# Handover from the expert-input phase to the expert-output phase: the last ScalarE trip peeled from its loop, and the first gate-weight matmuls re-placed on TensorE

A Trainium2 kernel in raw Bass, reviewed for correctness before it was run.

## The reference

~~~python
import math
import jax, jax.numpy as jnp
from jax import lax
import numpy as np
D_MODEL = 1024
BATCH = 1
SEQ = 256
DEPTH = 1
NSA_HEADS = 8
NSA_KV_GROUPS = 2
NSA_REP = NSA_HEADS // NSA_KV_GROUPS
NSA_DH = 64
CMP_LEN = 32
CMP_STRIDE = 16
CMP_HIDDEN = 256
SLC_BLOCK = 64
SLC_TOP_N = 16
WINDOW = 512
NSA_Q_CHUNK = 64
MLA_HEADS = 8
MLA_Q_RANK = 256
MLA_KV_RANK = 128
MLA_NOPE = 64
MLA_ROPE = 32
MLA_V = 64
MLA_Q_BLOCK = 128
ROPE_THETA = 10000.0
T5_BUCKETS = 32
T5_MAX_DIST = 128
PEER_HEADS = 8
PEER_N_KEYS = 128
PEER_N_EXPERTS = PEER_N_KEYS * PEER_N_KEYS
PEER_KEY_DIM = 128
PEER_TOPK = 16
PEER_TOKEN_CHUNK = 128
NORM_EPS = 1e-6
MASK_VALUE = -1e30
FORCE_BONUS = 1e4
NSA_Q_COLS = NSA_HEADS * NSA_DH
NSA_KV_COLS = 6 * NSA_KV_GROUPS * NSA_DH
NSA_GATE_COLS = 3 * NSA_HEADS
MERGE_GATE_COLS = 2 * D_MODEL
IN_SPLITS = (NSA_Q_COLS, NSA_KV_COLS, NSA_GATE_COLS, MLA_Q_RANK, MLA_KV_RANK, MLA_ROPE, MERGE_GATE_COLS)
IN_COLS = sum(IN_SPLITS)
kernel_name = "hybrid_nsa_mla_peer_layer"
def rmsnorm(x, g):
    xf = x.astype(jnp.float32)
    y = xf * lax.rsqrt(jnp.mean(xf * xf, axis=-1, keepdims=True) + NORM_EPS)
    return y.astype(x.dtype) * g
def masked_softmax(logits, mask, axis):
    logits = jnp.where(mask, logits.astype(jnp.float32), MASK_VALUE)
    m = jnp.max(logits, axis=axis, keepdims=True)
    e = jnp.exp(logits - m) * mask
    return e / jnp.maximum(jnp.sum(e, axis=axis, keepdims=True), 1e-30)
def t5_bucket(n):
    n = jnp.maximum(n, 0)
    max_exact = T5_BUCKETS // 2
    ratio = jnp.maximum(n, max_exact).astype(jnp.float32) / max_exact
    large = max_exact + (jnp.log(ratio) / math.log(T5_MAX_DIST / max_exact)
                         * (T5_BUCKETS - max_exact)).astype(jnp.int32)
    large = jnp.minimum(large, T5_BUCKETS - 1)
    return jnp.where(n < max_exact, n, large)
def split_cols(a, sizes):
    offsets = np.cumsum(np.array(sizes))[:-1].tolist()
    return jnp.split(a, offsets, axis=-1)
def apply_rope(x, cos, sin):
    half = x.shape[-1] // 2
    x1, x2 = x[..., :half], x[..., half:]
    return jnp.concatenate([x1 * cos - x2 * sin, x2 * cos + x1 * sin], axis=-1)
def nsa_mixer(q, kv, gate_logits, t5_bias, cmp_pos_k, cmp_pos_v,
              cmp_k_w1, cmp_k_w2, cmp_v_w1, cmp_v_w2):
    B, S, _ = q.shape
    G, R, Dh = NSA_KV_GROUPS, NSA_REP, NSA_DH
    scale = Dh ** -0.5
    q = q.reshape(B, S, G, R, Dh)
    kv = kv.reshape(B, S, 6, G, Dh)
    k_cr, v_cr, k_slc, v_slc, k_win, v_win = [kv[:, :, i] for i in range(6)]
    t5_gr = t5_bias.reshape(T5_BUCKETS, G, R)
    pos = jnp.arange(S, dtype=jnp.int32)
    NC = (S - CMP_LEN) // CMP_STRIDE + 1
    cmp_start = jnp.arange(NC, dtype=jnp.int32) * CMP_STRIDE
    cmp_tok = cmp_start[:, None] + jnp.arange(CMP_LEN, dtype=jnp.int32)[None, :]
    def compress(src, pos_emb, w1, w2):
        blk = src[:, cmp_tok] + pos_emb[None, None, :, None, :]
        blk = blk.transpose(0, 1, 3, 2, 4).reshape(B, NC, G, CMP_LEN * Dh)
        return jax.nn.gelu(blk @ w1, approximate=False) @ w2
    k_c = compress(k_cr, cmp_pos_k, cmp_k_w1, cmp_k_w2)
    v_c = compress(v_cr, cmp_pos_v, cmp_v_w1, cmp_v_w2)
    cmp_end = cmp_start + CMP_LEN - 1
    dist_c = pos[:, None] - cmp_end[None, :]
    mask_c = dist_c >= 0
    bias_c = t5_gr[t5_bucket(dist_c)].transpose(2, 3, 0, 1)
    logit_c = jnp.einsum('bsgrd,bcgd->bgrsc', q, k_c).astype(jnp.float32) * scale + bias_c
    p_c = masked_softmax(logit_c, mask_c, -1)
    o_cmp = jnp.einsum('bgrsc,bcgd->bsgrd', p_c.astype(v_c.dtype), v_c)
    NB = S // SLC_BLOCK
    blk_start = jnp.arange(NB, dtype=jnp.int32) * SLC_BLOCK
    overlap = ((cmp_start[:, None] < blk_start[None, :] + SLC_BLOCK)
               & (cmp_start[:, None] + CMP_LEN > blk_start[None, :])).astype(jnp.float32)
    imp = jnp.einsum('bgrsc,cn->bgsn', p_c, overlap)
    cur = pos // SLC_BLOCK
    j = jnp.arange(NB, dtype=jnp.int32)
    forced = (j[None, :] == 0) | (j[None, :] == cur[:, None]) | (j[None, :] == cur[:, None] - 1)
    future = blk_start[None, :] > pos[:, None]
    score = jnp.where(future, -1.0, jnp.where(forced, FORCE_BONUS, imp))
    top_n = min(SLC_TOP_N, NB)
    _, sel_idx = lax.top_k(score, top_n)
    k_sb = k_slc.reshape(B, NB, SLC_BLOCK, G, Dh).transpose(0, 3, 1, 2, 4)
    v_sb = v_slc.reshape(B, NB, SLC_BLOCK, G, Dh).transpose(0, 3, 1, 2, 4)
    k_wp = jnp.pad(k_win, ((0, 0), (WINDOW, 0), (0, 0), (0, 0)))
    v_wp = jnp.pad(v_win, ((0, 0), (WINDOW, 0), (0, 0), (0, 0)))
    C = NSA_Q_CHUNK
    NQ = S // C
    q_ch = q.reshape(B, NQ, C, G, R, Dh).transpose(1, 0, 2, 3, 4, 5)
    idx_ch = sel_idx.reshape(B, G, NQ, C, top_n).transpose(2, 0, 1, 3, 4)
    b_ix = jnp.arange(B)[:, None, None, None]
    g_ix = jnp.arange(G)[None, :, None, None]
    g_ix5 = jnp.arange(G)[None, :, None, None, None]
    def chunk_fn(args):
        c, qc, idx = args
        t = c * C + jnp.arange(C, dtype=jnp.int32)
        ks = k_sb[b_ix, g_ix, idx]
        vs = v_sb[b_ix, g_ix, idx]
        kpos = idx[..., None] * SLC_BLOCK + jnp.arange(SLC_BLOCK, dtype=jnp.int32)
        d_s = t[None, None, :, None, None] - kpos
        bias_s = jnp.moveaxis(t5_gr[t5_bucket(d_s), g_ix5], -1, 2)
        logit_s = jnp.einsum('bcgrd,bgcnkd->bgrcnk', qc, ks).astype(jnp.float32) * scale + bias_s
        p_s = masked_softmax(logit_s, (d_s >= 0)[:, :, None], (-2, -1))
        o_s = jnp.einsum('bgrcnk,bgcnkd->bcgrd', p_s.astype(vs.dtype), vs)
        kw = lax.dynamic_slice_in_dim(k_wp, c * C, WINDOW + C, axis=1)
        vw = lax.dynamic_slice_in_dim(v_wp, c * C, WINDOW + C, axis=1)
        wpos = c * C - WINDOW + jnp.arange(WINDOW + C, dtype=jnp.int32)
        d_w = t[:, None] - wpos[None, :]
        mask_w = (d_w >= 0) & (d_w < WINDOW) & (wpos[None, :] >= 0)
        bias_w = t5_gr[t5_bucket(d_w)].transpose(2, 3, 0, 1)
        logit_w = jnp.einsum('bcgrd,bkgd->bgrck', qc, kw).astype(jnp.float32) * scale + bias_w
        p_w = masked_softmax(logit_w, mask_w, -1)
        o_w = jnp.einsum('bgrck,bkgd->bcgrd', p_w.astype(vw.dtype), vw)
        return o_s, o_w
    o_slc, o_win = lax.map(chunk_fn, (jnp.arange(NQ, dtype=jnp.int32), q_ch, idx_ch))
    o_slc = o_slc.transpose(1, 0, 2, 3, 4, 5).reshape(B, S, G, R, Dh)
    o_win = o_win.transpose(1, 0, 2, 3, 4, 5).reshape(B, S, G, R, Dh)
    gate = jax.nn.sigmoid(gate_logits.astype(jnp.float32)).astype(q.dtype).reshape(B, S, G, R, 3)
    o = gate[..., 0:1] * o_cmp + gate[..., 1:2] * o_slc + gate[..., 2:3] * o_win
    return o.reshape(B, S, NSA_HEADS * Dh)
def mla_mixer(c_q_raw, c_kv_raw, k_rope_raw, q_norm_g, kv_norm_g, w_uq, w_ukv):
    B, S, _ = c_q_raw.shape
    H = MLA_HEADS
    q = (rmsnorm(c_q_raw, q_norm_g) @ w_uq).reshape(B, S, H, MLA_NOPE + MLA_ROPE)
    q_nope, q_rope = q[..., :MLA_NOPE], q[..., MLA_NOPE:]
    kv = (rmsnorm(c_kv_raw, kv_norm_g) @ w_ukv).reshape(B, S, H, MLA_NOPE + MLA_V)
    k_nope, v = kv[..., :MLA_NOPE], kv[..., MLA_NOPE:]
    inv_freq = ROPE_THETA ** (-jnp.arange(0, MLA_ROPE, 2, dtype=jnp.float32) / MLA_ROPE)
    ang = jnp.arange(S, dtype=jnp.float32)[:, None] * inv_freq[None, :]
    cos, sin = jnp.cos(ang).astype(q.dtype), jnp.sin(ang).astype(q.dtype)
    q_rope = apply_rope(q_rope, cos[None, :, None, :], sin[None, :, None, :])
    k_rope = apply_rope(k_rope_raw, cos[None], sin[None])
    scale = (MLA_NOPE + MLA_ROPE) ** -0.5
    QB = MLA_Q_BLOCK
    NQ = S // QB
    qn_b = q_nope.reshape(B, NQ, QB, H, MLA_NOPE).transpose(1, 0, 2, 3, 4)
    qr_b = q_rope.reshape(B, NQ, QB, H, MLA_ROPE).transpose(1, 0, 2, 3, 4)
    kpos = jnp.arange(S, dtype=jnp.int32)
    def block_fn(args):
        c, qn, qr = args
        t = c * QB + jnp.arange(QB, dtype=jnp.int32)
        logits = (jnp.einsum('bqhd,bkhd->bhqk', qn, k_nope)
                  + jnp.einsum('bqhd,bkd->bhqk', qr, k_rope)).astype(jnp.float32) * scale
        p = masked_softmax(logits, kpos[None, :] <= t[:, None], -1)
        return jnp.einsum('bhqk,bkhd->bqhd', p.astype(v.dtype), v)
    o = lax.map(block_fn, (jnp.arange(NQ, dtype=jnp.int32), qn_b, qr_b))
    return o.transpose(1, 0, 2, 3, 4).reshape(B, S, H * MLA_V)
def peer_ffn(xn, w_query, sub_keys, u, v):
    B, S, D = xn.shape
    T = B * S
    H, K = PEER_HEADS, PEER_TOPK
    xt = xn.reshape(T, D)
    q = (xt @ w_query).reshape(T, H, 2, PEER_KEY_DIM // 2)
    s = jnp.einsum('thpd,hpkd->thpk', q, sub_keys).astype(jnp.float32)
    s_top, i_top = lax.top_k(s, K)
    cand = s_top[:, :, 0, :, None] + s_top[:, :, 1, None, :]
    cand_idx = i_top[:, :, 0, :, None] * PEER_N_KEYS + i_top[:, :, 1, None, :]
    best, pick = lax.top_k(cand.reshape(T, H, K * K), K)
    expert = jnp.take_along_axis(cand_idx.reshape(T, H, K * K), pick, axis=-1)
    g = jax.nn.softmax(best, axis=-1)
    C = PEER_TOKEN_CHUNK
    NT = T // C
    def chunk_fn(args):
        xc, ec, gc = args
        ue = u[ec]
        ve = v[ec]
        a = jax.nn.gelu(jnp.einsum('chkd,cd->chk', ue, xc).astype(jnp.float32), approximate=False)
        return jnp.einsum('chk,chkd->cd', (gc * a).astype(ve.dtype), ve)
    y = lax.map(chunk_fn, (xt.reshape(NT, C, D), expert.reshape(NT, C, H, K), g.reshape(NT, C, H, K)))
    return y.reshape(B, S, D)
def setup_inputs(seed: int = 0) -> dict:
    key = jax.random.key(seed)
    ks = jax.random.split(key, 23)
    L = DEPTH
    def nrm(k, shape, scale):
        return jax.random.normal(k, shape, jnp.float32) * scale
    def gain(k, shape):
        return 1.0 + 0.01 * jax.random.normal(k, shape, jnp.float32)
    return {
        "x": nrm(ks[0], (BATCH, SEQ, D_MODEL), 1.0),
        "ln_mix_g": gain(ks[1], (L, D_MODEL)),
        "w_in": nrm(ks[2], (L, D_MODEL, IN_COLS), D_MODEL ** -0.5),
        "nsa_cmp_pos_k": nrm(ks[3], (L, CMP_LEN, NSA_DH), 0.1),
        "nsa_cmp_pos_v": nrm(ks[4], (L, CMP_LEN, NSA_DH), 0.1),
        "nsa_cmp_k_w1": nrm(ks[5], (L, CMP_LEN * NSA_DH, CMP_HIDDEN), (CMP_LEN * NSA_DH) ** -0.5),
        "nsa_cmp_k_w2": nrm(ks[6], (L, CMP_HIDDEN, NSA_DH), CMP_HIDDEN ** -0.5),
        "nsa_cmp_v_w1": nrm(ks[7], (L, CMP_LEN * NSA_DH, CMP_HIDDEN), (CMP_LEN * NSA_DH) ** -0.5),
        "nsa_cmp_v_w2": nrm(ks[8], (L, CMP_HIDDEN, NSA_DH), CMP_HIDDEN ** -0.5),
        "mla_q_norm_g": gain(ks[9], (L, MLA_Q_RANK)),
        "mla_kv_norm_g": gain(ks[10], (L, MLA_KV_RANK)),
        "mla_w_uq": nrm(ks[11], (L, MLA_Q_RANK, MLA_HEADS * (MLA_NOPE + MLA_ROPE)), MLA_Q_RANK ** -0.5),
        "mla_w_ukv": nrm(ks[12], (L, MLA_KV_RANK, MLA_HEADS * (MLA_NOPE + MLA_V)), MLA_KV_RANK ** -0.5),
        "w_branch_nsa": nrm(ks[13], (L, NSA_HEADS * NSA_DH, D_MODEL), (NSA_HEADS * NSA_DH) ** -0.5),
        "w_branch_mla": nrm(ks[14], (L, MLA_HEADS * MLA_V, D_MODEL), (MLA_HEADS * MLA_V) ** -0.5),
        "w_out": nrm(ks[15], (L, D_MODEL, D_MODEL), D_MODEL ** -0.5),
        "ln_ffn_g": gain(ks[16], (L, D_MODEL)),
        "peer_w_query": nrm(ks[17], (L, D_MODEL, PEER_HEADS * PEER_KEY_DIM), D_MODEL ** -0.5),
        "peer_sub_keys": nrm(ks[18], (L, PEER_HEADS, 2, PEER_N_KEYS, PEER_KEY_DIM // 2), (PEER_KEY_DIM // 2) ** -0.5),
        "peer_u": nrm(ks[19], (L, PEER_N_EXPERTS, D_MODEL), D_MODEL ** -0.5),
        "peer_v": nrm(ks[20], (L, PEER_N_EXPERTS, D_MODEL), 0.5),
        "t5_bias": nrm(ks[21], (T5_BUCKETS, NSA_HEADS), 0.2),
        "ln_final_g": gain(ks[22], (D_MODEL,)),
    }
def reference(x, ln_mix_g, w_in, nsa_cmp_pos_k, nsa_cmp_pos_v, nsa_cmp_k_w1, nsa_cmp_k_w2,
              nsa_cmp_v_w1, nsa_cmp_v_w2, mla_q_norm_g, mla_kv_norm_g, mla_w_uq, mla_w_ukv,
              w_branch_nsa, w_branch_mla, w_out, ln_ffn_g, peer_w_query, peer_sub_keys,
              peer_u, peer_v, t5_bias, ln_final_g):
    B, S, D = x.shape
    h = x
    for l in range(DEPTH):
        xn = rmsnorm(h, ln_mix_g[l])
        proj = xn @ w_in[l]
        nsa_q, nsa_kv, nsa_gate, c_q, c_kv, k_rope, merge_gate = split_cols(proj, IN_SPLITS)
        o_nsa = nsa_mixer(nsa_q, nsa_kv, nsa_gate, t5_bias, nsa_cmp_pos_k[l], nsa_cmp_pos_v[l],
                          nsa_cmp_k_w1[l], nsa_cmp_k_w2[l], nsa_cmp_v_w1[l], nsa_cmp_v_w2[l])
        o_mla = mla_mixer(c_q, c_kv, k_rope, mla_q_norm_g[l], mla_kv_norm_g[l],
                          mla_w_uq[l], mla_w_ukv[l])
        gates = jax.nn.sigmoid(merge_gate.astype(jnp.float32)).astype(x.dtype).reshape(B, S, 2, D)
        merged = gates[:, :, 0] * (o_nsa @ w_branch_nsa[l]) + gates[:, :, 1] * (o_mla @ w_branch_mla[l])
        h = h + merged @ w_out[l]
        hn = rmsnorm(h, ln_ffn_g[l])
        h = h + peer_ffn(hn, peer_w_query[l], peer_sub_keys[l], peer_u[l], peer_v[l])
    return rmsnorm(h, ln_final_g)
_drawn_inputs = setup_inputs
def setup_inputs(seed=0):
    import zlib
    import numpy as np
    out = dict(_drawn_inputs(seed))
    spreads = {}
    factors = {'ln_mix_g': 3.683,
     'nsa_cmp_pos_k': 4.527,
     'mla_q_norm_g': 8.0,
     'mla_kv_norm_g': 4.889,
     'ln_final_g': 31.934,
     'nsa_cmp_pos_v': 6.392,
     'ln_ffn_g': 7.728}
    for name, (base, spread) in spreads.items():
        noise = np.random.default_rng([zlib.crc32(name.encode()), seed]).standard_normal(out[name].shape)
        drawn = base * np.exp(spread * noise) if base else spread * noise
        out[name] = __import__('jax').numpy.asarray(drawn.astype(out[name].dtype))
    for name, factor in factors.items():
        out[name] = (out[name] * factor).astype(out[name].dtype)
    return out
~~~

## The kernel before

This version passed the check below.

Parts that the change does not touch are left out, as marked.

~~~python
import math
from contextlib import ExitStack
import numpy as np
import concourse.bass as bass
from concourse import mybir
P = 128
T = 256
NT = T // P
D = 1024
KT = D // P
H = 8
G = 2
R = H // G
DH = 64
CMP_LEN, CMP_STRIDE, CMP_HID = 32, 16, 256
NC = (T - CMP_LEN) // CMP_STRIDE + 1
NC0 = (P - CMP_LEN) // CMP_STRIDE + 1
LP = CMP_LEN // 2
Q_RANK, KV_RANK, NOPE, ROPE = 256, 128, 64, 32
QK = NOPE + ROPE
BUCKETS, MAX_DIST = 32, 128
NK = 128
TOPK = 16
EPS = 1e-6
MASKED = -1e30
Q_COLS = H * DH
REST = 3 * H + Q_RANK + KV_RANK + ROPE
# ... lines 28 to 32 left out
PART_A = MERGE0
CQ0, CKV0, KR0 = 3 * H, 3 * H + Q_RANK, 3 * H + Q_RANK + KV_RANK
DIST = T + P - 1
RING = 4
TB = 8
HALF = NK // 2
KEEP = P + NK + TOPK + 2 * KT
EARLY = 4 * LP + 3 + NT * ROPE + NT * NC + H + 2 * P + 2 * DH + T
STEPS = HALF // 2
UNROLL = RING // 2
LOOPS = STEPS // UNROLL
KH = KT // 2
def build(nc, x, g_fin, w_in, w1k, w1v, w_uq, w_ukv,
          w_bn, w_bm, w_out, w_query, keys_t, u_t, v_t, t5, one_hot, keep_pack, early_pack, out):
    fp32, u32 = mybir.dt.float32, mybir.dt.uint32
    ACT, ALU, AX = mybir.ActivationFunctionType, mybir.AluOpType, mybir.AxisListType
    ds = bass.ds
    ctx = ExitStack()
    with ctx:
        def sb(name, shape, dt=fp32):
            return ctx.enter_context(nc.sbuf_tensor(name, shape, dt))
        def sem(name):
            return ctx.enter_context(nc.semaphore(name))
# ... lines 56 to 64 left out
        def early(name, shape, dt=fp32):
            return before.enter_context(nc.sbuf_tensor(name, shape, dt))
# ... lines 67 to 97 left out
        MG = 13824
# ... lines 99 to 116 left out
        S = part(big, 24576, NT, 2 * H, NK)
# ... lines 118 to 148 left out
        E = w_(2, 2, T)
# ... lines 150 to 160 left out
        VB = part(sq, 0, H * DH)
# ... lines 162 to 171 left out
        A_ = sb("A", [P, 2 * TB * NK], bf16)
        B_ = [sb(f"B{n}", [P, 2 * TB * HALF], bf16) for n in range(3)]
# ... lines 174 to 180 left out
        A = [part(A_, s * TB * NK, TB, NK) for s in range(2)]
        B = [[part(b, s * TB * HALF, TB, HALF) for b in B_] for s in range(2)]
        as_f32 = lambda ap: ap.bitcast(fp32)
        rev_dram = nc.dram_tensor("bias_by_distance", [H, P, DIST], fp32, kind="Internal")
        ps = [ctx.enter_context(nc.psum_tensor(f"ps{n}", [P, 512], fp32)) for n in range(8)]
        Y_BANKS = ps[4:8]
# ... lines 187 to 218 left out
        best_sub, best_exp, picks_ready, pT_done, pT_ready = (
            sem(n) for n in ("best_sub", "best_exp", "picks_ready", "pT_done", "pT_ready"))
        gelu_done, ab_ready, g_done, w_done = (sem(n) for n in ("gelu_done", "ab_ready", "g_done", "w_done"))
        f_ssq, f_ms, f_root, out_ready = (
            sem(n) for n in ("f_ssq", "f_ms", "f_root", "out_ready"))
        CONSTS = 2
        (J_Q0, J_Q1, J_K, J_R0, J_R1, J_CK, J_V, J_C, J_CR, J_KN) = range(10)
        J_VM = J_KN + 4
        J_QN = J_VM + 2
        J_QT = J_QN + 4
        J_MG = J_QT + 4
        JOBS = J_MG + 8
        DVE_JOBS = (J_CK,)
        UNITS = 2 + 3 * NT * H // 2
# ... lines 233 to 252 left out
        def _(sp):
# ... lines 254 to 287 left out
            for s in range(RING):
                load(u_t, s, s)
            with sp.Fori(1, NK // RING) as it:
                for s in range(RING):
                    sp.wait_ge(lo_ready, (it * RING + s - RING + 1) * 2)
                    load(u_t, s, it * RING + s)
            with sp.Fori(0, NK // RING) as it:
                for s in range(RING):
                    sp.wait_ge(lo_ready, (it * RING + s + NK - RING + 1) * 2)
# ... lines 297 to 304 left out
        def _(pool):
# ... lines 306 to 308 left out
            pool.dma_start(biasM, bass.AP(rev_dram, P - 1, [[DIST - 1, P], [P * DIST, H], [1, T]])).then_inc(bias_in, 16)
            with pool.Fori(0, 2 * NK // RING) as it:
                for s in range(RING):
                    for f in range(2):
# ... lines 313 to 319 left out
        def _(act):
# ... lines 321 to 374 left out
                    last = nc.scalar.copy(mgT[:, 2 * c:2 * c + 2], b[:, :].rearrange("p (a t) -> p a t", t=T))
                last.then_inc(job_act, 1)
                if n == J_R1:
                    act.wait_ge(job_act, act_jobs_before(J_R1) + 1)
                    for i in range(NT):
                        nc.scalar.activation(sq[:, 0:Q_RANK], rest[:, i, CQ0:CKV0], ACT.Square,
                                             accum_out=ssq[:, 2 + i:3 + i])
                        link(nc.scalar.activation(sq[:, Q_RANK:Q_RANK + KV_RANK], rest[:, i, CKV0:KR0], ACT.Square,
                                                  accum_out=ssq[:, 4 + i:5 + i]))
                    nc.scalar.copy(rstd[:, 2:6], ssq[:, 2:6]).then_inc(c_ssq, 1)
                    act.wait_ge(c_ms, 1)
                    nc.scalar.activation(rstd[:, 2:6], ssq[:, 2:6], ACT.Sqrt).then_inc(c_root, 1)
            for n in range(J_KN):
                if n not in DVE_JOBS:
                    evacuate(n)
            act.wait_ge(hid_ps, 1)
            act.wait_ge(rev_out, 16)
            nc.scalar.activation(hidS, ps[6][0:G * NC, :], ACT.Gelu).then_inc(hid_act, 1)
            for n in range(J_KN, J_QT):
                evacuate(n)
            act.wait_ge(hT_ps, 1)
            for hid in range(2):
                nc.scalar.copy(hTk[:, hid], ps[7][:, hid * 32:hid * 32 + G * NC])
                src = ps[7][:, (2 + hid) * 32:(2 + hid) * 32 + G * NC].rearrange("p (g c) -> p g c", g=G)
                last = nc.scalar.copy(hTv[:, hid].rearrange("p (g r c) -> p g r c", g=G, r=R),
                                      src.unsqueeze(2).to_broadcast([P, G, R, NC]))
            last.then_inc(hid_ready, 1)
            act.wait_ge(kc_ps, 1)
            for g in range(G):
                nc.scalar.copy(kcT[g * DH:(g + 1) * DH, :], ps[6][g * DH:(g + 1) * DH, g * NC:(g + 1) * NC])
            nc.scalar.copy(vcs[0:H * NC, :], ps[6][0:H * NC, 64:64 + DH]).then_inc(kc_ready, 1)
            for i in range(NT):
                last = nc.scalar.activation(rest[:, i, 0:3 * H], rest[:, i, 0:3 * H], ACT.Exp, scale=-1.0)
            last.then_inc(gate_ready, 1)
            def exponentials(n):
                if n < 2:
                    act.wait_ge(cmp_sub, n + 1)
                    ncv = NC0 if n == 0 else NC
                    e = Ec[:, n].rearrange("p (h c) -> p h c", c=NC)[:, :, 0:ncv]
                    nc.scalar.activation(e, e, ACT.Exp).then_inc(cmp_exp, 1)
                else:
                    br, i, pr = unit(n)
                    act.wait_ge(max_ready, n - 1)
                    for j in range(2):
                        e = E[:, n % 2, j, 0:(i + 1) * P]
                        last = nc.scalar.activation(e, e, ACT.Exp, bias=nmx[:, n - 2, j:j + 1],
                                                    accum_out=sums[:, br * 2 + i, 2 * pr + j:2 * pr + j + 1])
                    last.then_inc(E_ready, 1)
            def output_transposes(q):
                act.wait_ge(oT_ps, q + 1)
                nc.scalar.copy(oT[:, (q // 2) * 4:(q // 2) * 4 + 4, (q % 2) * P:(q % 2 + 1) * P],
                               ps[q][:, :].rearrange("p (a t) -> p a t", t=P)).then_inc(oT_ready, 1)
            exponentials(0)
            for n in range(UNITS):
                act.wait_ge(T_done, n + 1)
                if n >= 2:
                    act.wait_ge(V_done, n - 1)
                if n < 2:
                    nc.scalar.copy(eT[n % 2][0:H * NC, 0:P], ps[4 + n % 2][0:H * NC, 0:P]).then_inc(eT_ready, 1)
                else:
                    w = 2 * (unit(n)[1] + 1) * P
                    nc.scalar.copy(eT[n % 2][:, 0:w], ps[4 + n % 2][:, 0:w]).then_inc(eT_ready, 1)
                if n + 1 < UNITS:
                    exponentials(n + 1)
                j, half = fill_job(n)
                if half != 0 and j is not None:
                    evacuate(j)
                if n in (22, 23):
                    output_transposes(n - 22)
            output_transposes(2)
            output_transposes(3)
            for c in range(KT):
                m = strided(mgT[:, c, 0:1], [[KT * T, 2], [1, T]])
                if c == 0:
                    act.wait_ge(job_act, act_jobs_before(JOBS))
                nc.scalar.activation(m, m, ACT.Sigmoid).then_inc(sig_ready, 1)
            for i in range(NT):
                for f in range(2):
                    q = 2 * i + f
                    act.wait_ge(h_ps, q + 1)
                    nc.scalar.activation(sq_h[:, q * 512:(q + 1) * 512], Y_BANKS[q][:, :], ACT.Square,
                                         accum_out=ssq[:, q:q + 1]).then_inc(ssq_ready, 1)
                act.wait_ge(ms_ready, NT + i + 1)
                nc.scalar.activation(ssq[:, 4 + i:5 + i], rstd[:, i:i + 1], ACT.Sqrt).then_inc(root_ready, 1)
            gained_transposes(4, 0, gffn)
            def split(c, slot, it, early_=False):
                act.wait_ge(raw_in[slot], (it + 1) * 16)
                for f in range(2):
                    if not early_:
                        act.wait_ge(half_used, c * 2 + (f - 3))
                    a, b = slot * D + f * KH * P, slot % 2 * D + f * KH * P
                    nc.scalar.copy(hi[:, b:b + KH * P], raw[:, a:a + KH * P]).then_inc(hi_ready, 1)
            act.wait_ge(xnT_act, 4)
            act.wait_ge(xnT_dve, 4)
            nc.scalar.copy(xh[:, :], xnT[:, :]).then_inc(xh_ready, 1)
            for j in range(4):
                if j >= 2:
                    split(j - 2, j - 2, 0, True)
                act.wait_ge(qp_done, j + 1)
                nc.scalar.copy(qpT[:, 2 * j:2 * j + 2], ps[j][:, :].rearrange("p (a t) -> p a t", t=T)).then_inc(qp_ready, 1)
            for q in range(2 * 4):
                i, f = divmod(q, 4)
                act.wait_ge(s_done, q + 1)
                nc.scalar.copy(S[:, i, 4 * f:4 * f + 4],
                               ps[q % 4][:, :].rearrange("p (a t) -> p a t", t=NK)).then_inc(s_ready, 1)
            def u_stage(it):
                for s in range(RING):
                    c = it * RING + s
                    split(c + 2, (s + 2) % RING, it + (s + 2) // RING)
                    act.wait_ge(half_used, c * 2 + 2)
                    nc.scalar.activation(big[:, ds(c * T, T)], ps[s % 2][:, 0:T], ACT.Gelu).then_inc(gelu_done, 1)
            def split_w(c, s):
                nc.scalar.copy(wh[:, s % 2 * T:(s % 2 + 1) * T], big[:, ds(c * T, T)]).then_inc(wh_ready, 1)
            def v_stage(it, last_=False):
                for s in range(RING):
                    c = it * RING + s
                    if last_ and s >= 2:
                        break
                    split(c + (NK + 2), (s + 2) % RING, it + (s + 2) // RING + NK // RING)
                    act.wait_ge(half_used, c * 2 + (2 * NK + 2))
                    split_w(c + 2, s)
            with act.Fori(0, 13) as it:
                u_stage(it)
            for i in range(NT):
                act.wait_ge(best_sub, i + 1)
                nc.scalar.activation(best[i], best[i], ACT.Exp).then_inc(best_exp, 1)
            with act.Fori(13, LOOPS) as it:
                u_stage(it)
            act.wait_ge(pT_done, 1)
            for s, dst in enumerate((i1T, i2T, gT)):
                last = nc.scalar.copy(dst[:, :], ps[2 + s // 2][:, (s % 2) * T:(s % 2 + 1) * T])
            last.then_inc(pT_ready, 1)
            with act.Fori(LOOPS, 2 * LOOPS) as it:
                u_stage(it)
            act.wait_ge(w_done, STEPS)
            split_w(0, 0)
            split_w(1, 1)
            with act.Fori(0, LOOPS - 1) as it:
                v_stage(it)
            for s in range(RING):
                c = (LOOPS - 1) * RING + s
                split(c + NK + 2, (s + 2) % RING, LOOPS - 1 + (s + 2) // RING + NK // RING)
                act.wait_ge(half_used, c * 2 + 2 * NK + 2)
                if s == 2:
                    act.wait_ge(w_done, 2 * STEPS)
                split_w(c + 2, s)
            with act.Fori(LOOPS, 2 * LOOPS - 1) as it:
                v_stage(it)
            v_stage(2 * LOOPS - 1, True)
            act.wait_ge(half_used, 4 * NK)
            for q in range(4):
                nc.scalar.activation(sq_fin[:, q * 512:(q + 1) * 512], Y_BANKS[q][:, :], ACT.Square,
                                     accum_out=ssq[:, q:q + 1]).then_inc(f_ssq, 1)
            act.wait_ge(f_ms, 1)
            nc.scalar.activation(ssq[:, 0:NT], rstd[:, 4:4 + NT], ACT.Sqrt).then_inc(f_root, 1)
        @block.vector
        def _(dve):
            chain = [0]
            vec = nc.vector
            def link(ins):
                chain[0] += 1
                ins.then_inc(dve_chain, 1)
                dve.wait_ge(dve_chain, chain[0])
            def self_wait(ins, sem_, count):
                ins.then_inc(sem_, 1)
                dve.wait_ge(sem_, count)
            def norm_x():
                for i in range(NT):
                    dve.wait_ge(ssq_ready, i + 1)
                    vec.tensor_scalar(rstd[:, i:i + 1], ssq[:, i:i + 1], 1.0 / D, EPS, ALU.mult, ALU.add).then_inc(ms_ready, 1)
                    dve.wait_ge(root_ready, i + 1)
                    link(vec.reciprocal(rstd[:, i:i + 1], ssq[:, i:i + 1]))
                    vec.tensor_scalar(scaled[0][:, i], x3[:, i], rstd[:, i:i + 1], None, ALU.mult).then_inc(xs_ready, 1)
            def norm_h():
                for i in range(NT):
                    r, q = rstd[:, i:i + 1], 2 * i
                    dve.wait_ge(ssq_ready, NT + q + 1)
                    link(vec.tensor_scalar(r, ssq[:, q:q + 1], 1.0 / D, EPS, ALU.mult, ALU.add))
                    dve.wait_ge(ssq_ready, NT + q + 2)
                    vec.scalar_tensor_tensor(r, ssq[:, q + 1:q + 2], 1.0 / D, r, ALU.mult, ALU.add).then_inc(ms_ready, 1)
                    dve.wait_ge(root_ready, NT + i + 1)
                    link(vec.reciprocal(r, ssq[:, 4 + i:5 + i]))
                    for f in range(2):
                        vec.tensor_scalar(scaled[1][:, i, f * 512:(f + 1) * 512], Y_BANKS[q + f][:, :], r, None,
                                          ALU.mult).then_inc(xs_ready, 1)
            def gained_transposes(first, bank, gain):
                for q in (1, 3):
                    dve.wait_ge(xT_ps, first + q + 1)
                    for m in range(4):
                        k = q % 2 * 4 + m
                        last = vec.tensor_scalar(xnT3[:, k, (q // 2) * P:(q // 2 + 1) * P],
                                                 ps[bank + q][:, m * P:(m + 1) * P], gain[:, k:k + 1], None, ALU.mult)
                    last.then_inc(xnT_dve, 1)
            norm_x()
            vec.memset(kpad, 0.0)
            vec.memset(Ec, 0.0)
            dve.wait_ge(const_in, CONSTS * 16)
            gained_transposes(0, 2, gmix)
            dve.wait_ge(c_ssq, 1)
            vec.tensor_scalar(ssq[:, 2:4], rstd[:, 2:4], 1.0 / Q_RANK, EPS, ALU.mult, ALU.add)
            vec.tensor_scalar(ssq[:, 4:6], rstd[:, 4:6], 1.0 / KV_RANK, EPS, ALU.mult, ALU.add).then_inc(c_ms, 1)
            dve.wait_ge(job_done, J_CK + 1)
            for kv in range(2):
                for par in range(2):
                    for g in range(G):
                        o = kv * T + par
                        rows = slice(g * DH, (g + 1) * DH)
                        last = vec.tensor_tensor(
                            blkT[par * DH:(par + 1) * DH, kv, :, g * NC:(g + 1) * NC],
                            strided(ps[J_CK % 2][rows, o:o + 1], [[2, LP], [CMP_STRIDE, NC]]),
                            bcast(posS[rows, 2 * kv + par], NC), ALU.add)
            last.then_inc(job_dve, 1)
            dve.wait_ge(c_root, 1)
            link(vec.reciprocal(ssq[:, 2:6], rstd[:, 2:6]))
            for i in range(NT):
                vec.tensor_scalar(rest[:, i, CQ0:CKV0], rest[:, i, CQ0:CKV0], ssq[:, 2 + i:3 + i], None, ALU.mult)
                last = vec.tensor_scalar(rest[:, i, CKV0:KR0], rest[:, i, CKV0:KR0], ssq[:, 4 + i:5 + i], None, ALU.mult)
            last.then_inc(cn_ready, 1)
            def rotate(x1, x2, c, s, heads, y1, y2):
                t = [r[:, 0:heads] for r in rot]
                vec.tensor_tensor(t[0], x1, c, ALU.mult)
                vec.tensor_tensor(t[1], x2, s, ALU.mult)
                vec.tensor_tensor(t[2], x2, c, ALU.mult)
                link(vec.tensor_tensor(t[3], x1, s, ALU.mult))
                vec.tensor_tensor(y1, t[0], t[1], ALU.subtract)
                return vec.tensor_tensor(y2, t[2], t[3], ALU.add)
            HR = ROPE // 2
            last = rotate(rest[:, :, KR0:KR0 + HR], rest[:, :, KR0 + HR:KR0 + ROPE], cosS, sinS, NT,
                          kpad[:, :, NOPE:NOPE + HR], kpad[:, :, NOPE + HR:QK])
            last.then_inc(kr_ready, 1)
            for i in range(NT):
                dve.wait_ge(job_act, act_jobs_before(J_QN + 2 * i + 1) + 1)
                q = qn[:, i].rearrange("p (h c) -> p h c", c=QK)
                last = rotate(q[:, :, NOPE:NOPE + HR], q[:, :, NOPE + HR:QK], spread(cosS[:, i], H), spread(sinS[:, i], H),
                              H, q[:, :, NOPE:NOPE + HR], q[:, :, NOPE + HR:QK])
                self_wait(last, rope_ready, i + 1)
            dve.wait_ge(kc_ready, 1)
            vec.tensor_tensor(VB[0:H * NC, :].rearrange("p (h d) -> p h d", d=DH), spread(vcs[0:H * NC, :], H),
                              bcast(hmaskS[0:H * NC, :], DH), ALU.mult).then_inc(vb_ready, 1)
            dve.wait_ge(bias_in, 16)
            dve.wait_ge(gate_ready, 1)
# ... lines 616 to 661 left out
            for n in range(2, UNITS):
# ... lines 663 to 670 left out
                self_wait(vec.scalar_tensor_tensor(e, lg, scale, bias, ALU.mult, ALU.add), L_free, n + 1)
                vec.tensor_reduce(nmx[:, n - 2], e, AX.X, ALU.max, negate=True).then_inc(max_ready, 1)
                if n in (3, 4):
                    combine(n - 3)
                if n >= 5 and n % 2:
                    combine(2 + (n - 5) // 2)
            combine(13)
# ... lines 678 to 735 left out
            def spread_picks(it, s, half):
                n = it * UNROLL + s
                tok = ds(n * TB, TB)
                a, b = A[s % 2], part(marks, 0, TB, HALF)
                if not (half == 0 and isinstance(it, int) and it == 0 and s == 0):
                    dve.wait_ge(ab_ready, n + half * STEPS)
                vec.tensor_tensor(a, spread(iotaB[:, :], TB), bcast(i1T[:, tok], NK), ALU.is_equal)
                vec.tensor_tensor(b, spread(iotaB[:, half * HALF:(half + 1) * HALF], TB),
                                  bcast(i2T[:, tok], HALF), ALU.is_equal).then_inc(b_marked, 1)
                dve.wait_ge(b_marked, n + (half * STEPS + 1))
                for m in range(3):
                    last = vec.tensor_tensor(B[s % 2][m], b, bcast(gp[m][:, tok], HALF), ALU.mult)
                last.then_inc(ab_ready, 1)
            def weigh(it, s, half):
                n = it * UNROLL + s
                w = bigT[:, ds(n * TB, TB), half * HALF:(half + 1) * HALF]
                dve.wait_ge(g_done, n + (half * STEPS + 1))
                vec.tensor_tensor(w, ps[2 + s % 2][:, :].rearrange("p (t c) -> p t c", t=TB), w, ALU.mult).then_inc(w_done, 1)
            def rest_of_w(c, s):
                dve.wait_ge(wh_ready, c + 1)
# ... lines 756 to 758 left out
            spread_picks(0, 0, 0)
            with dve.Fori(0, LOOPS - 1) as it:
                for s in range(UNROLL):
                    spread_picks(it + (s + 1) // UNROLL, (s + 1) % UNROLL, 0)
                    weigh(it, s, 0)
            for s in range(UNROLL):
                if s + 1 < UNROLL:
                    spread_picks(LOOPS - 1, s + 1, 0)
                weigh(LOOPS - 1, s, 0)
            rest_of_w(0, 0)
            rest_of_w(1, 1)
# ... lines 770 to 774 left out
            def second_half(it, s):
# ... lines 776 to 779 left out
                rest_of_w(c + 5, 1)
            with dve.Fori(0, LOOPS - 1) as it:
                for s in range(UNROLL):
                    second_half(it, s)
            for s in range(UNROLL):
                weigh(LOOPS - 1, s, 1)
            with dve.Fori(HALF // 2, NK // 2) as it:
                for j in range(2):
                    rest_of_w(it * 2 + j, j)
# ... lines 789 to 800 left out
        def _(pe):
            def mm(o, lhsT, rhs, start=True, stop=True, **kw):
                return nc.tensor.matmul(o, lhsT, rhs, start=start, stop=stop, **kw)
            def transpose(o, a):
# ... lines 805 to 823 left out
            def job(n, half=None):
                if n >= 2 and half != 1:
                    wait_job_evacuated(pe, n - 2)
                b = ps[n % 2]
# ... lines 828 to 947 left out
            for n in range(UNITS):
# ... lines 949 to 973 left out
                first = n < 2 or n % 2 == 0
                if first and gr >= 2:
                    pe.wait_ge(O_free, gr - 1)
                pe.wait_ge(eT_ready, n + 1)
# ... lines 978 to 984 left out
                        for k in range(i + 1):
                            c = (j * (i + 1) + k) * P
                            val = Vn[:, k, br * P:(br + 1) * P] if br < 2 else Vm[:, k, hd // 2 * P:(hd // 2 + 1) * P]
                            last = mm(b[:, hd % 4 * P:(hd % 4 + 1) * P], eT[n % 2][:, c:c + P], val, start=k == 0, stop=k == i)
                last.then_inc(V_done, 1)
                if n < 2 or n % 2:
                    pe.wait_ge(V_done, n + 1)
                    pe.sem_inc(O_done, 1)
            for q in (2, 3):
                pe.wait_ge(O_free, 12 if q == 2 else 14)
                transpose_outputs(q)
            for q in range(4):
                i, f = divmod(q, 2)
                mm(Y_BANKS[q][:, :], identS, x3[:, i, f * 512:(f + 1) * 512], stop=False, skip_group_check=True)
            pe.wait_ge(oT_ready, 4)
            pe.wait_ge(wb_in, 32)
            for c in range(KT):
                if c >= 2:
                    pe.wait_ge(br_free, c - 1)
                for m in range(2):
                    last = project(ps[c % 2 + 2][:, m * T:(m + 1) * T], lambda k: wb[:, m, k, c * P:(c + 1) * P], 4,
                                   oT[:, 4 * m:4 * m + 4])
                last.then_inc(br_done, 1)
            pe.wait_ge(wo_in, 16)
            pe.wait_ge(merged_ready, KT)
            for q in range(4):
                i, f = divmod(q, 2)
                for k in range(KT):
                    last = mm(Y_BANKS[q][:, :], mergedT[:, k, i * P:(i + 1) * P], wo[:, k, f * 512:(f + 1) * 512],
                              start=False, stop=False, skip_group_check=True)
                last.then_inc(h_ps, 1)
            transpose_xs(1, 0)
            pe.wait_ge(xnT_act, 4)
            pe.wait_ge(xnT_dve, 4)
            pe.wait_ge(wq_in, 16)
            for j in range(4):
                for m in range(2):
                    hd = 2 * j + m
                    last = project(ps[j][:, m * T:(m + 1) * T], lambda k: wq[:, k, hd * P:(hd + 1) * P])
                last.then_inc(qp_done, 1)
            pe.wait_ge(keys_in, 16)
            for q in range(2 * 4):
                i, f = divmod(q, 4)
                if q == 0:
                    pe.wait_ge(qp_ready, 4)
                if q >= 4:
                    pe.wait_ge(s_ready, q - 3)
                for m in range(4):
                    side, hd = divmod(4 * f + m, H)
                    rows = slice(side * DH, (side + 1) * DH)
                    last = mm(ps[q % 4][:, m * NK:(m + 1) * NK], qpT[rows, hd, i * P:(i + 1) * P], keysT[rows, hd])
                last.then_inc(s_done, 1)
            def expert_inputs(it, s):
                c = it * RING + s
                if not (isinstance(it, int) and it == 0 and s < 2):
                    pe.wait_ge(gelu_done, c - 1)
                for k in range(KT):
                    if k % KH == 0:
                        pe.wait_ge(lo_ready, c * 2 + (k // KH + 1))
                    w, m = s % 2 * D + k * P, slice(k * T, (k + 1) * T)
                    o = ps[s % 2][:, 0:T]
                    mm(o, hi[:, w:w + P], xh[:, m], start=k == 0, stop=False)
                    mm(o, hi[:, w:w + P], xl[:, m], start=False, stop=False)
                    last = mm(o, lo[:, w:w + P], xh[:, m], start=False, stop=k == KT - 1)
                    if k % KH == KH - 1:
                        last.then_inc(half_used, 1)
            def pick_weights(it, s, half):
                n = it * UNROLL + s
                pe.wait_ge(ab_ready, n + (half * STEPS + 1))
                if not (half == 0 and isinstance(it, int) and it == 0):
                    pe.wait_ge(w_done, n + (half * STEPS - 1))
                for t in range(TB):
                    o = ps[2 + s % 2][:, t * HALF:(t + 1) * HALF]
                    for m in range(3):
                        last = mm(o, A[s % 2][:, t], B[s % 2][m][:, t], start=m == 0, stop=m == 2)
                last.then_inc(g_done, 1)
            def expert_outputs(it, s):
                c = it * RING + s
                pe.wait_ge(wl_ready, c + 1)
                for f in range(2):
                    pe.wait_ge(lo_ready, c * 2 + (2 * NK + f + 1))
                    vs = slice(s % 2 * D + f * 512, s % 2 * D + (f + 1) * 512)
                    for i in range(NT):
                        o = Y_BANKS[2 * i + f][:, :]
                        tok = slice(s % 2 * T + i * P, s % 2 * T + (i + 1) * P)
                        for w, val in ((wh, hi), (wh, lo), (wl, hi)):
                            last = mm(o, w[:, tok], val[:, vs], start=False, stop=False, skip_group_check=True)
                    last.then_inc(half_used, 1)
            pe.wait_ge(s_ready, 8)
            pe.wait_ge(xl_ready, 1)
            for s in range(RING):
                expert_inputs(0, s)
            with pe.Fori(1, LOOPS) as it:
                for s in range(RING):
                    expert_inputs(it, s)
            pe.wait_ge(picks_ready, NT)
            for s in range(3):
                for i in range(NT):
                    c = (s % 2) * T + i * P
                    last = transpose(ps[2 + s // 2][:, c:c + P], picks[s][:, i])
            last.then_inc(pT_done, 1)
            for s in range(RING):
                expert_inputs(LOOPS, s)
                if s == 0:
                    pe.wait_ge(pT_ready, 1)
                if s % 2:
                    pick_weights(0, s // 2, 0)
            with pe.Fori(1, LOOPS - 1) as it:
                for s in range(RING):
                    expert_inputs(it + LOOPS, s)
                    if s % 2:
                        pick_weights(it, s // 2, 0)
            for s in range(RING):
                expert_inputs(2 * LOOPS - 1, s)
                if s in (1, 2):
                    pick_weights(LOOPS - 1, s - 1, 0)
            with pe.Fori(0, LOOPS - 1) as it:
                for s in range(RING):
                    expert_outputs(it, s)
                    if s % 2:
                        pick_weights(it, s // 2, 1)
            for s in range(RING):
                expert_outputs(LOOPS - 1, s)
                if s in (1, 2):
                    pick_weights(LOOPS - 1, s - 1, 1)
            with pe.Fori(LOOPS, 2 * LOOPS) as it:
                for s in range(RING):
                    expert_outputs(it, s)
def constants():
    f = np.float32
    dist = (T - 1) - np.arange(DIST)
    n = np.maximum(dist, 0)
    half = BUCKETS // 2
    ratio = np.maximum(n, half).astype(f) / f(half)
    large = half + (np.log(ratio) / f(math.log(MAX_DIST / half)) * f(BUCKETS - half)).astype(np.int32)
    bucket = np.where(n < half, n, np.minimum(large, BUCKETS - 1))
    bucket = np.where(dist < 0, BUCKETS, bucket)
    one_hot = (np.arange(BUCKETS + 1)[:, None] == bucket[None, :]).astype(f)
    inv = f(10000.0) ** (-np.arange(0, ROPE, 2, dtype=f) / f(ROPE))
    ang = (np.arange(T, dtype=f)[:, None] * inv[None, :]).astype(f)
    tiles = lambda a: np.ascontiguousarray(a.reshape(NT, P, -1).transpose(1, 0, 2)).astype(f)
    keys, p = np.arange(T), np.arange(P)[:, None]
    causal = np.where(P + p - keys[None, :] >= 0, f(0), f(MASKED)).astype(f)
    ends = np.arange(NC) * CMP_STRIDE + CMP_LEN - 1
    return {
        "ident": np.eye(P, dtype=f),
        "one_hot": one_hot,
        "cos": tiles(np.cos(ang)), "sin": tiles(np.sin(ang)),
        "causal": causal,
        "cmp_mask": tiles((np.arange(T)[:, None] >= ends[None, :]).astype(f)),
        "head_mask": np.concatenate([np.repeat(np.eye(H, dtype=f), NC, axis=0), np.zeros((P - H * NC, H), f)]),
        "iota": np.tile(np.arange(NK, dtype=f), (P, 1)),
        "iota16": np.tile(np.arange(TOPK, dtype=f), (P, 1)),
    }
def kernel(**inputs):
    import concourse.bacc as bacc
    from concourse.bass_utils import run_bass_kernel_spmd
    a = {k: np.asarray(val) for k, val in inputs.items()}
    cols = lambda g: g.reshape(-1, P).T
    pos = lambda g: np.concatenate([g.reshape(LP, 2, DH).transpose(2, 1, 0)] * G)
    w = a["w_in"][0]
    kv = w[:, Q_COLS:Q_COLS + 6 * P].reshape(D, 6, G, DH)
    end = Q_COLS + 6 * P
    w_in = np.concatenate([
        w[:, :Q_COLS].reshape(D, G, R, DH).transpose(0, 2, 1, 3).reshape(D, Q_COLS),
        kv[:, 2].reshape(D, P), kv[:, 4].reshape(D, P), kv[:, 3].reshape(D, P), kv[:, 5].reshape(D, P),
        w[:, end:end + REST], kv[:, 0].reshape(D, P), kv[:, 1].reshape(D, P), w[:, end + REST:]], axis=1)
    w2k = a["nsa_cmp_k_w2"][0]
    c = constants()
    rows = lambda z: z.reshape(2, P, -1).transpose(1, 0, 2)
    pack = lambda *z: np.concatenate([t.reshape(P, -1) for t in z], axis=1)
    arrays = {
        "x": a["x"].reshape(T, D),
        "g_fin": a["ln_final_g"],
        "w_in": w_in,
        "w1k": a["nsa_cmp_k_w1"][0], "w1v": a["nsa_cmp_v_w1"][0],
        "w_uq": a["mla_w_uq"][0], "w_ukv": a["mla_w_ukv"][0],
        "w_bn": a["w_branch_nsa"][0], "w_bm": a["w_branch_mla"][0], "w_out": a["w_out"][0],
        "w_query": a["peer_w_query"][0],
        "keys_t": a["peer_sub_keys"][0].transpose(1, 3, 0, 2).reshape(P, H, NK),
        "u_t": a["peer_u"][0].reshape(NK, NK, KT, P).transpose(1, 3, 2, 0).reshape(NK, P, KT * NK),
        "v_t": a["peer_v"][0].reshape(NK, NK, D).transpose(1, 0, 2),
        "t5": np.concatenate([a["t5_bias"], np.full((1, H), MASKED, np.float32)]),
        "one_hot": c["one_hot"],
        "keep_pack": pack(c["ident"], c["iota"], c["iota16"], cols(a["ln_mix_g"][0]), cols(a["ln_ffn_g"][0])),
        "early_pack": pack(pos(a["nsa_cmp_pos_k"][0]), pos(a["nsa_cmp_pos_v"][0]), cols(a["mla_q_norm_g"][0]),
                           cols(a["mla_kv_norm_g"][0]), c["cos"], c["sin"], c["cmp_mask"], c["head_mask"],
                           rows(np.concatenate([w2k, w2k], axis=1)), rows(a["nsa_cmp_v_w2"][0]), c["causal"]),
    }
    arrays = {k: np.ascontiguousarray(val) for k, val in arrays.items()}
    nc = bacc.Bacc("TRN2", target_bir_lowering=False, num_devices=1)
    aps = {k: nc.dram_tensor(k, val.shape, mybir.dt.from_np(val.dtype), kind="ExternalInput").ap()
           for k, val in arrays.items()}
    out = nc.dram_tensor("out", (T, D), mybir.dt.float32, kind="ExternalOutput").ap()
    build(nc, out=out, **aps)
    r = run_bass_kernel_spmd(nc, [arrays], core_ids=[0])
    return r.results[0]["out"].reshape(1, T, D)
~~~

## The change

The change shortens the hand-over between the `u` pass and the `v` pass of the PEER layer. ScalarE's last `u_stage` trip is peeled from its loop so that the split of weight chunk 0 (`split_w(0, 0)`) is issued before the last Gelu. VectorE and TensorE can then start on chunk 0 of the output pass while that Gelu still runs. On TensorE the first two `pick_weights` groups move to after the third and fourth chunk of their trip, which gives VectorE more time to build the first one-hot operands.

~~~diff
--- before.py
+++ after.py
@@ -476,12 +476,15 @@
                 i, f = divmod(q, 4)
                 act.wait_ge(s_done, q + 1)
                 nc.scalar.copy(S[:, i, 4 * f:4 * f + 4],
                                ps[q % 4][:, :].rearrange("p (a t) -> p a t", t=NK)).then_inc(s_ready, 1)
-            def u_stage(it):
+            def u_stage(it, last_=False):
                 for s in range(RING):
                     c = it * RING + s
                     split(c + 2, (s + 2) % RING, it + (s + 2) // RING)
+                    if last_ and s == RING - 1:
+                        act.wait_ge(w_done, STEPS)
+                        split_w(0, 0)
                     act.wait_ge(half_used, c * 2 + 2)
                     nc.scalar.activation(big[:, ds(c * T, T)], ps[s % 2][:, 0:T], ACT.Gelu).then_inc(gelu_done, 1)
             def split_w(c, s):
                 nc.scalar.copy(wh[:, s % 2 * T:(s % 2 + 1) * T], big[:, ds(c * T, T)]).then_inc(wh_ready, 1)
@@ -503,12 +506,11 @@
             act.wait_ge(pT_done, 1)
             for s, dst in enumerate((i1T, i2T, gT)):
                 last = nc.scalar.copy(dst[:, :], ps[2 + s // 2][:, (s % 2) * T:(s % 2 + 1) * T])
             last.then_inc(pT_ready, 1)
-            with act.Fori(LOOPS, 2 * LOOPS) as it:
+            with act.Fori(LOOPS, 2 * LOOPS - 1) as it:
                 u_stage(it)
-            act.wait_ge(w_done, STEPS)
-            split_w(0, 0)
+            u_stage(2 * LOOPS - 1, True)
             split_w(1, 1)
             with act.Fori(0, LOOPS - 1) as it:
                 v_stage(it)
             for s in range(RING):
@@ -1086,10 +1088,10 @@
             for s in range(RING):
                 expert_inputs(LOOPS, s)
                 if s == 0:
                     pe.wait_ge(pT_ready, 1)
-                if s % 2:
-                    pick_weights(0, s // 2, 0)
+                if s >= 2:
+                    pick_weights(0, s - 2, 0)
             with pe.Fori(1, LOOPS - 1) as it:
                 for s in range(RING):
                     expert_inputs(it + LOOPS, s)
                     if s % 2:
~~~

## The check

The check is the build for the chip, then a run in the instruction-level simulator with its race detector on. The run must end, and the outputs must be finite and agree with the reference within bounds. The ways it can end:

A. it passes
B. a data race: two accesses to the same memory (SBUF, PSUM or DRAM) that nothing orders, a PSUM bank conflict among them
C. a semaphore race: a wait that different increments can meet, or an increment or clear that is not ordered with a wait and can change what the wait sees
D. deadlock or hang: instructions wait on each other for ever, whether the build finds the cycle, the simulator stops, or the run times out
E. NaN or inf turns up in an output or on the way
F. wrong values: finite, but they differ from the reference by more than the check allows
G. a read of memory that was never written or still holds another tile's data, or an access out of bounds
H. the build refuses the kernel: no space, an operand or instruction that the hardware rules do not allow, or a check of the builder such as low-precision accumulation
I. the chip stops the program with an error

## The review, before the run

Constants: `RING`=4, `STEPS`=32, `UNROLL`=2, `LOOPS`=16, `NK`=128.

**Trip counts on ScalarE.** The loops cover trips 0–12, 13–15 and 16–30, and the peeled call is `u_stage(31, True)`. Chunks 0–127 are each handled once, and `gelu_done` still ends at 128. `split` in the peeled trip covers chunks 126–129. Its `raw_in` targets are 32·16 for slots 2 and 3, then 33·16 for slots 0 and 1, as the loop gave. `split_w` is defined before the first call of `u_stage`. `ds` with Python integers was already used by the old `split_w(0, 0)`.

**Deadlock at the earlier `act.wait_ge(w_done, STEPS)`.**
- ScalarE now waits for 32 first-half `weigh` steps before Gelu 127, so none of them may need that Gelu.
- `weigh` n=31 needs `g_done` 32, which comes from `pick_weights(LOOPS - 1, 1, 0)`, issued after chunk 126.
- That pick needs `ab_ready` 32 and `w_done` 30. VectorE issues `spread_picks` 31 before `weigh` 30, and `weigh` 29 has already passed.
- Chunk 126 needs `gelu_done` 125 and chunk 127 needs 126. ScalarE has issued Gelus 124–126 by then.
- The splits of chunks 128 and 129 also precede the wait, so Pool is not starved of `hi`. There is no cycle.

**Buffers `wh`, `wl`, `xh`, `xl`, whatever they overlay.** `split_w(0, 0)` now precedes the explicit `half_used` 256 wait. However, `split(129, ...)` with f=1 already waited on 129·2+1−3 = 256. All `expert_inputs` matmuls are therefore finished before `wh` is written, as before.

**Lost ordering: `wh_ready` 1 no longer implies that Gelu 127 is done.** This place deserves the least trust.
- Second-half `weigh` reads and writes `big` chunks 64–127, including 127.
- VectorE runs `rest_of_w(0, 0)` and then `rest_of_w(1, 1)` before any second-half step. The second call waits for `wh_ready` 2.
- That increment comes from `split_w(1, 1)`, which ScalarE issues after Gelu 127 on its in-order queue. The order that `wh_ready` 1 used to give is now given by `wh_ready` 2.
- On VectorE and TensorE, only `rest_of_w(0, 0)` and `expert_outputs(0, 0)` can overlap Gelu 127. The first works on `big` chunk 0, `wh` and `wl`, while the Gelu writes chunk 127.

**PSUM.** Gelu 127 reads `ps[1]`. The overlapping `expert_outputs(0, 0)` writes `Y_BANKS` (`ps[4:8]`). The next chunk and the following pick need `wl_ready` 2, hence `wh_ready` 2. The Trainium skill's PSUM page makes collisions a matter of bank and quadrant, and these banks are disjoint.

**Chunk 0 and 1 data.** Both lie in columns 0:64, complete after `w_done` 32. ScalarE has waited for that count before either `split_w`. `wh_ready` increments stay in the order chunk 0, chunk 1, 2, and so on, so the counts in `rest_of_w` hold.

**Re-placed picks.**
- `s >= 2` gives `pick_weights(0, 0, 0)` after chunk 66 and `pick_weights(0, 1, 0)` after chunk 67, so n=0 and n=1 appear once each. The next loop continues with n=2.
- Banks are still `ps[2]` and `ps[3]`. The `pT_ready` wait at s=0 still protects the transposes that ScalarE reads there.
- VectorE builds n=1 before `weigh` 0, so `ab_ready` 2 arrives. `spread_picks` 2 reuses `A[0]` only after `weigh` 0 saw `g_done` 1.
- The first `weigh` needs Gelus 0–63. Chunk 66 waits for `gelu_done` 65, stronger than the previous 64.
- The later pick delays the first `weigh` on VectorE; the waits in `expert_inputs` do not name `w_done`, but from n = 2 on the picks between the `u` chunks wait for `w_done` n − 1.

**Semaphores.** `half_used` comes only from TensorE, `w_done` only from VectorE, and `wh_ready` only from ScalarE. Reaching 257 early cannot upset a `>= 256` wait.

**Numerics and operands.** The arithmetic, dtypes, shapes and accumulation order within each bank are unchanged.

Chances: A 93%, B 3%, C 0.5%, D 1.5%, E 0.3%, F 1%, G 0.3%, H 0.3%, I 0.1%.

Forecast: A

## The result

The version passed the check.

## Which parts matter

Each of these was run through the same check:

- the change without its part at lines 484 to 484 (from `act.wait_ge(half_used, c * 2 + 2)`) of the kernel before: failed with a data race ("RaceCondition: Single-core race (core 0) / READ(big) without proper synchronization with prior op WRITE(big) which is DVE instruction #664, but this READ is only synchronized with DVE instructions through #663. / Prior Instruction I-2273 : DVE TensorTensor wait:S[g_done]>=31 out=[dt.float32@big_set+240:[[32768, 128], [1, 8], [256, 64]]] in=[dt.float32@ps2_set:[[512, 128], [1, 512]], dt.float32@big_set+240:[[32768, 128], [1, 8], [256, 64]]] op=AluOpType.mult  update:S[w_done]++1")
- the change without its part at lines 507 to 510 (from `with act.Fori(LOOPS, 2 * LOOPS) as it:`) of the kernel before: passed the check

## Why

**Weighted chunks before they are split.** `split_w(c, s)` copies `big[:, ds(c * T, T)]`, which VectorE's first-half `weigh` steps update in place for chunks 0 to 63. The moved lines `act.wait_ge(w_done, STEPS)` and `split_w(0, 0)` stand inside the peeled trip. `split_w(1, 1)` comes later in ScalarE's program, so one wait for 32 covers both copies.

The run without the lines inserted before the Gelu's `half_used` wait decides this point. It failed with a data race: a read of `big` against a VectorE write that waits for `g_done` 31 and starts at `big_set+240`. `weigh` waits for `n + (half * STEPS + 1)` and starts at token `n * TB`, so the write is n = 30 of the first half.

That run has no `w_done` wait before `split_w(1, 1)`, and `split_w(1, 1)` is the first printed reader on that path; the message does not name the reader. The "through #663" also fits the code. ScalarE knows VectorE's progress through `half_used` 256, chunk 127 follows pick 31, and pick 31 waits for `ab_ready` 32. The last multiply of `spread_picks` n = 31 stands directly before `weigh` n = 30. Linking #663 to that multiply is an inference.

**No cycle at the earlier wait.** In the peeled trip, `split(129, ...)` with f = 1 waits for `half_used` 129·2 + 1 − 3 = 256. TensorE has then finished chunk 127, and pick 31 precedes chunk 127 in its program. Nothing that `weigh` 31 needs is behind Gelu 127.

The position does matter. With the wait at `s == 0`, ScalarE would wait for `w_done` 32 before Gelu 124. TensorE would stand at chunk 126, ahead of pick 31, waiting for `gelu_done` 125, which is Gelu 124's increment. That would hang (not run).

**Gelu 127 against the second half.** `wh_ready` 1 no longer implies that chunk 127 is written. VectorE calls `rest_of_w(0, 0)` and then `rest_of_w(1, 1)`, and the second waits for `wh_ready` 2. That increment belongs to `split_w(1, 1)`, behind the last Gelu. A second-half `weigh` moved ahead of `rest_of_w(1, 1)` would hang: its `g_done` 33 comes from a pick behind `expert_outputs(0, 1)`, which waits for `wl_ready` 2, the increment of `rest_of_w(1, 1)` (not run).

**`wh` and PSUM.** The `half_used` 256 seen at `split(129, ...)` also means that every `u` matmul is finished before `wh` is written. The Gelu reads `ps[1]` while `expert_outputs(0, 0)` writes `Y_BANKS`, which are `ps[4:8]`.

**Re-placed picks.** `if s >= 2` with `pick_weights(0, s - 2, 0)` issues n = 0 after chunk 66 and n = 1 after chunk 67, once each. The run with the old ScalarE loop kept passed, so this move passes the check without the peel. Had `s // 2` been kept under `s >= 2`, n = 1 would be issued twice and n = 0 never. `g_done` would still count 2, and `weigh` 0 would take the old transposes in `ps[2]` as weights (not run).

**Not settled.** No run shows the peel with the old pick placement. No timing is shown, so the gain is unknown. The run without the inserted lines also drops `split_w(0, 0)` itself, so it does not test the position of the wait, only that a wait is needed.

## On a chip

No run on a chip is shown. `wh_ready` 2 comes from `split_w(1, 1)`, which follows Gelu 127 on ScalarE, whose queue the Trainium skill's PSUM page describes as a strict FIFO; the page states queue order, not when an earlier write has landed. That rests on the code and that page; whether the overlap saves time on the chip rests on nothing shown.

## The review in hindsight

The forecast was right, and two steps decided it. The first is "ScalarE has waited for that count before either `split_w`". The run without the inserted lines raced on `big` against first-half `weigh` n = 30, so that wait is what keeps the copies in order.

The second is "The order that `wh_ready` 1 used to give is now given by `wh_ready` 2". It found an ordering that the change weakens and closed it with the order of the two `rest_of_w` calls. No run shown tests that step by itself.

The deadlock paragraph is correct but longer than needed. The review noted under buffers that `split(129, ...)` waits for `half_used` 256. The same line shows that pick 31, which precedes chunk 127 on TensorE, has already been issued when ScalarE reaches the moved wait. Its account of the re-placed picks agrees with the run that kept the old ScalarE loop and passed.

## What to carry to other kernels

When a loop's last trip is peeled so that work from the next phase can start early, list every order that the old position gave for free, and find the wait that now gives each one. A wait that moves with the work may also protect later instructions: here one `w_done` wait covered the next copy too, and dropping it together with the first copy gave a data race. For a wait moved earlier, walk the producer's program up to the needed increment and check that nothing on that path waits for an instruction now behind the wait.
